# A change to a kernel

A Trainium2 kernel in Tile. Each change is traced through the code before it is run; then its result is given, and at the end why.

## The inputs

From the reference program:

~~~python
D_MODEL = 1024
BATCH = 1
SEQ = 256
DEPTH = 1
POOL_WINDOWS = (2, 4, 8, 16)
POOL_GROUPS = len(POOL_WINDOWS)
POOL_WIDTH = D_MODEL // 2
POOL_GROUP_DIM = POOL_WIDTH // POOL_GROUPS
ATTN_HEADS = 8
HEAD_DIM = 64
ATTN_WIDTH = ATTN_HEADS * HEAD_DIM
MOBA_BLOCK = 256
MOBA_TOPK = 3
MOBA_Q_CHUNK = 64
ROPE_THETA = 500000.0
ROT_DIM = HEAD_DIM // 4
N_BRANCHES = 2
IN_PROJ_WIDTH = POOL_WIDTH + 3 * ATTN_WIDTH + N_BRANCHES * D_MODEL
PEER_HEADS = 8
PEER_NKEYS = 128
PEER_EXPERTS = PEER_NKEYS * PEER_NKEYS
PEER_QDIM = 256
PEER_HALF = PEER_QDIM // 2
PEER_TOPK = 16
PEER_TOKEN_CHUNK = 128
EPS = 1e-6
NEG = -1e30
CHUNK = 64
N_HEADS_A = 8
N_HEADS_B = 8
D_A = N_HEADS_A * HEAD_DIM
D_B = N_HEADS_B * HEAD_DIM
D_MIX = D_A + D_B
N_LEFT_CHUNKS = 8
BAND_CHUNKS = N_LEFT_CHUNKS + 1
REL_CLIP = 128
Q_BLOCK = 128
D_FF = 2816
CONV_WIDTH = 3
LN_EPS = 1e-5
DEEPNORM_ALPHA = (2.0 * DEPTH) ** 0.25
DEEPNORM_BETA = (8.0 * DEPTH) ** -0.25
PROJ_COLS = 3 * D_A + N_HEADS_A + 3 * D_B
def setup_inputs(seed=0):
    out = dict(first_inputs(seed))
    for name, value in second_inputs(seed + 1).items():
        if name != "x":
            out[name + "_2"] = value
    return out
def setup_inputs(seed=0):
    import zlib
    import numpy as np
    out = dict(_drawn_inputs(seed))
    spreads = {}
    factors = {'b_ada': 4.549,
     'norm_mix_g': 8.0,
     'pool_scale': 3.049,
     'norm_ffn_g': 18.483,
     'norm_final_g': 2.731,
     'b_forget_2': 37.784,
     'rel_bias_2': 3.541,
     'ln1_b_2': 2.828,
     'conv_b_2': 6.493,
     'ln2_b_2': 2.839}
    for name, (base, spread) in spreads.items():
        noise = np.random.default_rng([zlib.crc32(name.encode()), seed]).standard_normal(out[name].shape)
        drawn = base * np.exp(spread * noise) if base else spread * noise
        out[name] = __import__('jax').numpy.asarray(drawn.astype(out[name].dtype))
    for name, factor in factors.items():
        out[name] = (out[name] * factor).astype(out[name].dtype)
    return out
~~~

## The kernel

This version passes the check below. Parts that the changes do not touch are left out, as marked.

~~~python
from contextlib import ExitStack
import concourse.bass as bass
import concourse.tile as tile
from concourse import mybir
from concourse._compat import with_exitstack
F32 = mybir.dt.float32
F32R = mybir.dt.float32r
I32 = mybir.dt.int32
U32 = mybir.dt.uint32
AF = mybir.ActivationFunctionType
OP = mybir.AluOpType
AX = mybir.AxisListType
T, D = 256, 1024
KC = D // 128
NKEY = 128
NH, K = 8, 16
BIG = 1e30
EPS = 1e-6
LN_EPS = 1e-5
ALPHA = 2.0 ** 0.25
D_FF = 2816
FC = D_FF // 128
class Weights:
    def __init__(self, nc, pool, blocks, raw_ahead, split_ahead):
        self.nc, self.pool, self.blocks = nc, pool, blocks
        self.raw_ahead, self.split_ahead = raw_ahead, split_ahead
        self.raw, self.parts, self.ring, self.n_raw, self.n_split = {}, {}, set(), 0, 0
        self.limit, self.queue = len(blocks), nc.sync
    def _tile(self, i, tag, dt, bufs):
        a, b = self.blocks[i][1]
        t = self.pool.tile([128, 1056], dt, tag=tag, name=tag, bufs=bufs)
        return t[:, :a * b].rearrange("p (a b) -> p a b", a=a)
    def _split(self, i):
        raw = self.raw[i]
        if not self.blocks[i][2]:
            self.parts[i] = raw
            return
        hi = self._tile(i, "hi", F32R, self.split_ahead)
        lo = self._tile(i, "lo", F32R, self.split_ahead)
        self.nc.scalar.copy(hi, raw)
        self.nc.vector.tensor_tensor(lo, raw, hi.bitcast(F32), op=OP.subtract)
        self.parts[i] = (hi, lo)
        self.ring.discard(i)
    def place(self, i, t):
        a, b = self.blocks[i][1]
        self.raw[i] = t[:, :a * b].rearrange("p (a b) -> p a b", a=a)
        self.queue.dma_start(self.raw[i], self.blocks[i][0])
    def prefetch(self, upto=None):
        upto = min(len(self.blocks) if upto is None else upto, self.limit)
        while self.n_raw < upto and (self.n_raw in self.raw or len(self.ring) < self.raw_ahead):
            i = self.n_raw
            if i not in self.raw:
                self.raw[i] = self._tile(i, "raw", F32, self.raw_ahead)
                self.queue.dma_start(self.raw[i], self.blocks[i][0])
                self.ring.add(i)
            self.n_raw += 1
    def ensure(self, first, upto):
        self.ring = {i for i in self.ring if i >= first}
        self.prefetch()
        while self.n_split < min(upto, self.n_raw):
            self._split(self.n_split)
            self.n_split += 1
            self.prefetch()
    def get(self, i, ahead=None):
        self.ensure(i, i + (ahead or self.split_ahead))
        return self.parts.pop(i)
class Steps:
    def __init__(self, *gens):
        self.gens = list(gens)
    def run(self, n=1):
        for _ in range(n):
            while self.gens:
                try:
                    next(self.gens[0])
                    break
                except StopIteration:
                    self.gens.pop(0)
    def drain(self):
        while self.gens:
            self.run()
@with_exitstack
def fused_blocks_kernel(ctx: ExitStack, tc: tile.TileContext, a, out: bass.AP):
    nc = tc.nc
    ctx.enter_context(tc.manual_schedule())
    const = ctx.enter_context(tc.tile_pool(name="const", bufs=1))
    big = ctx.enter_context(tc.tile_pool(name="big", bufs=1))
    wpool = ctx.enter_context(tc.tile_pool(name="wpool", bufs=1))
    ps = ctx.enter_context(tc.tile_pool(name="ps", bufs=1, space=bass.MemoryType.PSUM))
    def slot(tag, name, dt=F32):
        return big.tile([128, 2048], dt, tag=tag, name=name)
    def slot3(tag, name, a_, dt=F32):
        return slot(tag, name, dt).rearrange("p (a b) -> p a b", a=a_)
    mm_pool = []
    def open_mm():
        mm_es = ExitStack()
        mm_pool[:] = [mm_es, mm_es.enter_context(tc.tile_pool(name="mm", bufs=2, space=bass.MemoryType.PSUM))]
    def close_mm():
        mm_pool[0].close()
    def mm_tile():
        return mm_pool[1].tile([128, 512], F32, tag="mm", name="mm")
    def aux_tile(name="aux"):
        return ps.tile([128, 512], F32, tag="aux", name=name, bufs=2)
    def mm3(o, lh, ll, rh, rl, first, last):
        nc.tensor.matmul(o, lh, rh, start=first, stop=False)
        nc.tensor.matmul(o, lh, rl, start=False, stop=False)
        nc.tensor.matmul(o, ll, rh, start=False, stop=last)
    def split(hi, lo, src):
        nc.scalar.copy(hi, src)
        nc.vector.tensor_tensor(lo, src, hi.bitcast(F32), op=OP.subtract)
    blocks, W = [], {}
    def block(src, shape, do_split=True):
        blocks.append((src, shape, do_split))
        return len(blocks) - 1
    def cols(key, w, c0, n):
        src = w[:, c0:c0 + n].rearrange("(k p) f -> p k f", p=128)
        W[key] = [block(src[:, k:k + 4], (4, n)) for k in range(0, w.shape[0] // 128, 4)]
    def add_dot(n):
        W["dot", n] = block(a["w_ada_t"][n * 128:(n + 1) * 128].rearrange("p (o f) -> p o f", o=1), (1, 1024), False)
    def add_ada(g, kc, half):
        c0 = g * 2048 + half * 1024
        W["ada", g, kc, half] = block(a["w_ada"][0][kc * 128:(kc + 1) * 128, c0:c0 + 1024]
                                      .rearrange("p (o f) -> p o f", o=2), (2, 512), False)
    def in_block(j, g):
        src = a["w_in"][0][g * 512:(g + 1) * 512, j * 256:(j + 1) * 256].rearrange("(k p) f -> p k f", p=128)
        W.setdefault(("in", j), []).append(block(src, (4, 256)))
    FIRST = (2, 3, 4, 5)
    for g in range(2):
        for kc in range(4 * g, 4 * g + 4):
            add_dot(8 + kc)
            add_dot(kc)
        for j in FIRST:
            in_block(j, g)
    later = [(g, kc, half) for g in (1, 2) for kc in range(KC) for half in range(2)]
    for j in (6, 7, 0, 1, 8, 9, 10, 11, 12, 13, 14, 15):
        for g in range(2):
            in_block(j, g)
            add_ada(*later.pop(0))
    for j in range(4):
        for key, name in (("bp", "w_branch_pool"), ("ba", "w_branch_attn")):
            cols((key, j), a[name][0], j * 256, 256)
            add_ada(*later.pop(0))
    for j in range(4):
        cols(("out", j), a["w_out"][0], j * 256, 256)
    for j in range(8):
        cols(("wq", j), a["peer_wq"][0], j * 256, 256)
    in2_order = [1544, 2056, 2568, 1800, 2312, 2824, 256, 768, 1280, 0, 512, 1024]
    for c0 in in2_order:
        cols(("in2", c0), a["w_in_2"][0], c0, 264 if c0 == 1280 else 256)
    w_out2 = a["w_out_2"][0].rearrange("(k p) f -> p k f", p=128)
    for g in (1, 0):
        for j in range(4):
            W["out2", g, j] = block(w_out2[:, 4 * g:4 * g + 4, j * 256:(j + 1) * 256], (4, 256))
    w_up, w_down = a["w_up_2"][0], a["w_down_2"][0]
    for j in range(FC // 2 + 1):
        if j < FC // 2:
            cols(("up", j, 0), w_up, j * 256, 256)
            cols(("up", j, 1), w_up, D_FF + j * 256, 256)
        if j > 0:
            for kc in (2 * j - 2, 2 * j - 1):
                W["down", kc] = block(w_down[kc * 128:(kc + 1) * 128].rearrange("p (o f) -> p o f", o=1), (1, 1024))
    ws = Weights(nc, wpool, blocks, 7, 4)
    wq_blocks = [i for j in range(8) for i in W["wq", j]]
    def place(tag, first):
        t = slot3(tag, "wq" + tag, 2)
        for n in range(2):
            ws.place(wq_blocks[first + n], t[:, n])
    side, ada_side = [Steps()], [Steps()]
    def ends(outs, i, kc, n):
        return kc == 0 and i == 0, kc == n - 1 and i == len(outs) - 1
    def token_major(key, acts, outs, steps=(1, 1), shared=True):
        n = len(W[key]) * 4
        for g, i in enumerate(W[key]):
            w = ws.get(i)
            for t, o in enumerate(outs):
                ts = slice(t * 128, (t + 1) * 128)
                for k in range(4):
                    kc = 4 * g + k
                    h, l = acts(kc)
                    mm3(o, h[:, ts], l[:, ts], w[0][:, k, :], w[1][:, k, :], *(ends(outs, t, kc, n) if shared else (kc == 0, kc == n - 1)))
            ada_side[0].run()
            side[0].run(steps[g])
    def feature_major(key, acts, outs, steps=(1, 1)):
        n = len(W[key]) * 4
        for g, i in enumerate(W[key]):
            w = ws.get(i)
            for f, o in enumerate(outs):
                fs = slice(f * 128, (f + 1) * 128)
                for k in range(4):
                    kc = 4 * g + k
                    h, l = acts(kc)
                    mm3(o, w[0][:, k, fs], w[1][:, k, fs], h, l, *ends(outs, f, kc, n))
            ada_side[0].run()
            side[0].run(steps[g])
    def parts(hi, lo):
        return lambda kc: (hi[:, kc, :], lo[:, kc, :])
    def halves(o):
        return [o[:, 0:256], o[:, 256:512]]
    def pair3(o):
        return o.rearrange("p (c t) -> p c t", c=2)
    c_col = const.tile([128, 2, KC], F32, name="c_col")
    nc.sync.dma_start(c_col[:, 0], a["c_t"])
    ada_buf = slot3("A", "ada_buf", 2)
    c_all, ada_out = ada_buf[:, 0], ada_buf[:, 1]
    nc.sync.dma_start(c_all, a["c"].to_broadcast([128, D]))
    xT = slot3("B", "xT", KC)
    nc.sync.dma_start(xT, a["x_t"])
    vcol = const.tile([128, 76], F32, name="vcol")
    nc.sync.dma_start(vcol, a["cols1"])
    ws.prefetch(6)
    ident = const.tile([128, 128], F32, name="ident")
    nc.scalar.dma_start(ident, a["ident"])
    es = ExitStack()
    tmp = es.enter_context(tc.tile_pool(name="tmp1", bufs=2))
    pp = es.enter_context(tc.tile_pool(name="pp1", bufs=1, space=bass.MemoryType.PSUM))
    open_mm()
    ones = const.tile([128, 128], F32, name="ones")
    nc.vector.memset(ones, 1.0)
    eps_t = const.tile([128, 2], F32, name="eps_t")
# ... lines 219 to 223 left out
    G_MIX, P_SCALE, G_FFN, G_FIN = 48, 56, 60, 68
    modc = const.tile([128, 48], F32, name="modc")
    def square_sums(o, sq, dcs):
        for dc in dcs:
            for t in range(2):
                nc.tensor.matmul(o[:, t:t + 1], sq[:, dc, t * 128:(t + 1) * 128], ones[:, 0:1],
                                 start=dc == 0 and t == 0, stop=dc == KC - 1 and t == 1)
    def rstd_rows(o, rstd):
        nc.scalar.activation(rstd, o[:, 0:2], AF.Sqrt, bias=eps_t[:, 0:1], scale=1.0 / D)
        nc.vector.reciprocal(rstd, rstd)
        rows = o[:, 128:384]
        for t in range(2):
            nc.tensor.matmul(rows[:, t * 128:(t + 1) * 128], rstd[:, t:t + 1].to_broadcast([128, 128]), ident,
                             start=t == 0, stop=t == 1)
        return rows
    def softmax(tmp, neg):
        mn = tmp.tile([128, 2], F32, tag="mn", name="mn")
        sm = tmp.tile([128, 2], F32, tag="sm", name="sm")
        p = tmp.tile([128, 384], F32, tag="p", name="p", bufs=3)
        cs = (slice(0, 128), slice(128, 384))
        for i, s in enumerate(cs):
            nc.vector.tensor_reduce(mn[:, i:i + 1], neg[:, s], axis=AX.X, op=OP.min)
        for i, s in enumerate(cs):
            nc.scalar.activation(p[:, s], neg[:, s], AF.Exp, bias=mn[:, i:i + 1], scale=-1.0,
                                 accum_out=sm[:, i:i + 1])
        nc.vector.reciprocal(sm, sm)
        for i, s in enumerate(cs):
            nc.vector.tensor_scalar(p[:, s], p[:, s], sm[:, i:i + 1], None, op0=OP.mult)
        return p
    def attention(pp, tmp, qT, kT, v, logits, y_hi, y_lo, heads=range(8)):
        p, pts, yp = {}, {}, {}
        for i in range(8 + 3):
            if 0 <= i - 2 < 8:
                h = heads[i - 2]
                pt = pp.tile([128, 384], F32, tag="s", name="pt", bufs=2)
                for n in range(3):
                    nc.tensor.transpose(pt[:, n * 128:(n + 1) * 128], p[h][:, n * 128:(n + 1) * 128], ident)
                pts[h] = tmp.tile([128, 384], F32, tag="pts", name="pts")
                nc.scalar.copy(pts[h], pt)
            if 0 <= i - 3 < 8:
                h = heads[i - 3]
                c, b = h // 2, 64 * (h % 2)
                if b == 0:
                    yp[c] = pp.tile([128, 256], F32, tag="y", name="yp", bufs=1)
                vs, tp = slice(h * 64, (h + 1) * 64), (0, b)
                nc.tensor.matmul(yp[c][b:b + 64, 0:256], v[:, 0, vs], pts[h][:, 0:256], start=True, stop=False,
                                 tile_position=tp)
# ... lines 271 to 274 left out
            if i < 8:
                h = heads[i]
                c, b = h // 2, 64 * (h % 2)
                sc = pp.tile([128, 384], F32, tag="s", name="sc", bufs=2)
# ... lines 279 to 284 left out
                neg = tmp.tile([128, 384], F32, tag="neg", name="neg")
                logits.finish(h, neg, sc)
                p[h] = softmax(tmp, neg)
            yield
    sq = slot3("E", "sq", KC)
    rstd = const.tile([128, 2], F32, name="rstd")
    nc.scalar.activation(sq, xT, AF.Square)
    xn = slot3("F", "xn", KC)
    def mod_dot(n):
        w = ws.get(W["dot", n], 1)
        nc.vector.scalar_tensor_tensor(ada_out, w[:, 0], 1.0, c_all, op0=OP.mult, op1=OP.mult, accum_out=modc[:, n:n + 1])
    mod_row = {}
    def modulation():
        for g in (1, 2):
            mp = pp.tile([128, 512], F32, tag="o", name="mp")
            for kc in range(KC):
                for half in range(2):
                    w = ws.get(W["ada", g, kc, half])
                    for n in range(2):
                        j = 2 * half + n
                        nc.tensor.matmul(mp[32 * j:32 * j + 32, :], c_rep[:, kc, :], w[:, n, :],
                                         start=kc == 0, stop=kc == KC - 1, tile_position=(0, 32 * j))
                    if (kc, half) == (KC - 1, 1):
                        mod_row[g] = tmp.tile([128, 512], F32, tag="modrow", name="modrow", bufs=1)
                        nc.vector.tensor_copy(mod_row[g], mp)
                    if (g, kc, half) == (2, 1, 0):
                        mod_columns(1)
                    yield
    def mod_columns(g):
        mt = aux_tile("mt")
        for b in range(4):
            nc.tensor.transpose(mt[:, b * 128:(b + 1) * 128], mod_row[g][:, b * 128:(b + 1) * 128], ident)
        v = mt.rearrange("p (b j r) -> p j b r", b=4, j=4)[:, :, :, 0]
        s = slice(16 * g, 16 * g + 16)
        nc.vector.tensor_tensor(modc[:, s].rearrange("p (j b) -> p j b", j=4), v,
                                vcol[:, s].rearrange("p (j b) -> p j b", j=4), op=OP.add)
    A1 = const.tile([128, KC], F32, name="A1")
    def subtract(lo, full, hi):
        nc.vector.tensor_tensor(lo, full, hi.bitcast(F32), op=OP.subtract)
    def affine_split(his, los, fulls, srcs, scales, biases, between=None):
        last = None
        for hi, lo, f, src, scale, bias in zip(his, los, fulls, srcs, scales, biases):
            nc.scalar.activation(hi, src, AF.Identity, bias=bias, scale=scale)
            nc.vector.tensor_scalar(f, src, scale, bias, op0=OP.mult, op1=OP.add)
            if last:
                subtract(*last)
            last = (lo, f, hi)
            if between:
                next(between, None)
        subtract(*last)
    def blocks_of(t):
        return [t[:, kc, :] for kc in range(KC)]
    def columns(t, c0=0):
        return [t[:, c0 + kc:c0 + kc + 1] for kc in range(KC)]
    hh, hl = slot3("C", "hh", KC, F32R), slot3("D", "hl", KC, F32R)
    full = (tmp.tile([128, 256], F32, tag="mtmp", name="mtmp", bufs=3) for _ in range(KC))
    qk = slot3("G", "qk", 8)
    qT, kT = qk[:, 0:4, :], qk[:, 4:8, :]
    uv = slot3("H", "uv", 4)
    utok, vtok = uv[:, 0:2, :], uv[:, 2:4, :]
    h_parts = parts(hh, hl)
    qk_ps = [mm_tile(), mm_tile()] + [pp.tile([128, 512], F32, tag=tag, name="qk_ps") for tag in ("o", "y")]
    raws = {}
    def rope(j):
        rp = aux_tile("rp")
        nc.tensor.matmul(rp, rot, raws[j], start=True, stop=True)
        t = tmp.tile([128, 2, 256], F32, tag="rtmp", name="rtmp")
        nc.vector.tensor_tensor(t, pair3(rp), cs[:, 1:2, :].to_broadcast([128, 2, 256]), op=OP.mult)
        dst = qk[:, 2 * (j - 2):2 * (j - 2) + 2, :]
        nc.vector.tensor_tensor(dst, pair3(raws[j]), cs[:, 0:1, :].to_broadcast([128, 2, 256]), op=OP.mult)
        nc.vector.tensor_tensor(dst, dst, t, op=OP.add)
    for g in range(2):
        ks = slice(4 * g, 4 * g + 4)
        for kc in range(4 * g, 4 * g + 4):
            mod_dot(8 + kc)
            mod_dot(kc)
            if kc == 2:
                sq_ps = aux_tile()
                square_sums(sq_ps, sq, range(KC))
                rs = rstd_rows(sq_ps, rstd)
            if kc in (3, 4):
                nc.vector.tensor_tensor(xn[:, ks], xT[:, ks], rs[:, None, :].to_broadcast([128, 4, 256]), op=OP.mult)
        for c0 in (4 * g, 8 + 4 * g):
            nc.vector.tensor_tensor(modc[:, c0:c0 + 4], modc[:, c0:c0 + 4], vcol[:, c0:c0 + 4], op=OP.add)
        nc.vector.scalar_tensor_tensor(A1[:, ks], modc[:, 8 + 4 * g:12 + 4 * g], 1.0,
                                       vcol[:, G_MIX + 4 * g:G_MIX + 4 * g + 4], op0=OP.add, op1=OP.mult)
        affine_split(blocks_of(hh)[ks], blocks_of(hl)[ks], full, blocks_of(xn)[ks], columns(A1)[ks], columns(modc)[ks],
                     (ws.ensure(W["in", FIRST[0]][g], W["in", FIRST[0]][g] + n) for n in (0, 1, 1, 2)))
        if g == 0:
            rot = tmp.tile([128, 128], F32, name="rot", bufs=1)
            nc.scalar.dma_start(rot, a["rot"])
            cs = tmp.tile([128, 2, 256], F32, name="cs", bufs=1)
            nc.scalar.dma_start(cs, a["rope"])
        for j, o in zip(FIRST, qk_ps):
            w = ws.get(W["in", j][g])
            for f, of in enumerate(halves(o)):
                fs = slice(f * 128, (f + 1) * 128)
                for k in range(4):
                    kc = 4 * g + k
                    mm3(of, w[0][:, k, fs], w[1][:, k, fs], *h_parts(kc), *ends(halves(o), f, kc, KC))
            if g == 1:
                if j > FIRST[0]:
                    rope(j - 1)
                raws[j] = tmp.tile([128, 512], F32, tag="qraw", name="qraw")
                nc.scalar.activation(raws[j], o, AF.Copy, scale=-0.125 if j < 4 else 1.0)
    rope(FIRST[-1])
    cmask = const.tile([128, 384], F32, name="cmask")
    nc.sync.dma_start(cmask, a["cmask"])
    band = slot("K", "band")[:, :1536].rearrange("p (g f) -> p g f", g=4)
    nc.sync.dma_start(band, a["band"])
    pw = tmp.tile([128, 4, 128], F32, name="pw", bufs=1)
    nc.sync.dma_start(pw, a["pool_w"][0].rearrange("g i o -> i g o"))
    keyT = slot3("L", "keyT", 16)
    nc.sync.dma_start(keyT, a["keys_t"])
    nc.vector.tensor_tensor(c_col[:, 0], c_col[:, 0], c_col[:, 1], op=OP.mult)
    c_rep = const.tile([128, KC, 32], F32, name="c_rep")
    nc.vector.tensor_copy(c_rep, c_col[:, 0, :, None].to_broadcast([128, KC, 32]))
    ada_side[0] = Steps(modulation())
    def token_block(j, dst):
        o = mm_tile()
        token_major(("in", j), h_parts, halves(o))
        c0 = (j % 2) * 256
        nc.scalar.copy(dst[:, :, c0:c0 + 256], pair3(o))
    token_block(6, vtok)
    token_block(7, vtok)
    class CausalLogits:
        add = None
        @staticmethod
        def finish(h, neg, sc):
            nc.vector.tensor_tensor(neg, sc, cmask, op=OP.add)
    def two_parts(tag, name):
        t = slot3(tag, name, 8, F32R)
        return t[:, 0:4, :], t[:, 4:8, :]
    yh, yl = two_parts("I", "y_moba")
    poh, pol = two_parts("J", "y_pool")
    def pool_steps():
        df = {}
        for i in range(5):
            if i > 0:
                g = i - 1
                o = aux_tile("pl2")
                nc.tensor.matmul(o[:, :256], pw[:, g, :], df[g], start=True, stop=True)
                m = tmp.tile([128, 256], F32, tag="pm", name="pm")
                nc.scalar.activation(m, o[:, :256], AF.Copy, scale=vcol[:, P_SCALE + g:P_SCALE + g + 1])
                split(poh[:, g, :], pol[:, g, :], m)
            if i < 4:
                gs = slice(i * 128, (i + 1) * 128)
                o = aux_tile("pl")
                nc.tensor.matmul(o[:, 0:256], utok[:, 0, gs], band[:, i, 0:256], start=True, stop=False)
                nc.tensor.matmul(o[:, 128:256], utok[:, 1, gs], band[:, i, 256:384], start=False, stop=True)
                df[i] = tmp.tile([128, 256], F32, tag="df", name="df")
                nc.scalar.copy(df[i], o[:, :256])
            yield
    side[0] = Steps(attention(pp, tmp, qT, kT, vtok, CausalLogits, yh, yl), pool_steps())
    token_block(0, utok)
    token_block(1, utok)
    gate = [slot3("E", "gate_p", KC), slot3("F", "gate_a", KC)]
    for j in range(8, 16):
        o = mm_tile()
        feature_major(("in", j), h_parts, halves(o))
        fc, b = (2 * (j - 8)) % 8, (j - 8) // 4
        if j == 11:
            nc.scalar.activation(gate[0][:, 0:6], gate[0][:, 0:6], AF.Sigmoid)
        nc.scalar.activation(gate[b][:, fc:fc + 2, :], pair3(o), AF.Copy if j < 11 else AF.Sigmoid)
    side[0].drain()
    warm = const.tile([128, 1], F32, name="warm")
    nc.scalar.activation(warm, eps_t[:, 0:1], AF.Sqrt)
    place("G", 2)
    place("K", 11)
    mh, ml = slot3("C", "mh", KC, F32R), slot3("D", "ml", KC, F32R)
    for j in range(4):
        m = []
        for n, (key, y) in enumerate((("bp", parts(poh, pol)), ("ba", parts(yh, yl)))):
            o = mm_tile()
            feature_major((key, j), y, halves(o))
            t = tmp.tile([128, 2, 256], F32, tag=f"m{n}", name=f"m{n}")
            nc.vector.tensor_tensor(t, pair3(o), gate[n][:, 2 * j:2 * j + 2], op=OP.mult)
            m.append(t)
        nc.vector.tensor_tensor(m[0], m[0], m[1], op=OP.add)
        split(mh[:, 2 * j:2 * j + 2, :], ml[:, 2 * j:2 * j + 2, :], m[0])
    mod_columns(2)
    A2 = const.tile([128, KC], F32, name="A2")
    nc.vector.scalar_tensor_tensor(A2, modc[:, 32:40], 1.0, vcol[:, G_FFN:G_FFN + 8], op0=OP.add, op1=OP.mult)
    place("J", 4)
    sq2 = slot3("E", "sq2", KC)
    xa = slot3("A", "xa", KC)
    sq_ps = pp.tile([128, 512], F32, tag="y", name="sq_ps2")
    for j in range(4):
        o = mm_tile()
        feature_major(("out", j), parts(mh, ml), halves(o))
        if j:
            square_sums(sq_ps, sq2, (2 * j - 2, 2 * j - 1))
        for f in range(2):
            dc = 2 * j + f
            nc.vector.scalar_tensor_tensor(xT[:, dc, :], o[:, f * 256:(f + 1) * 256], modc[:, 16 + dc:17 + dc],
                                           xT[:, dc, :], op0=OP.mult, op1=OP.add)
            nc.scalar.activation(sq2[:, dc, :], xT[:, dc, :], AF.Square)
            nc.scalar.activation(xa[:, dc, :], xT[:, dc, :], AF.Copy, scale=A2[:, dc:dc + 1])
    square_sums(sq_ps, sq2, (6, 7))
    rs = rstd_rows(sq_ps, rstd)
    h2h, h2l = slot3("C", "h2h", KC, F32R), slot3("D", "h2l", KC, F32R)
    h2T = slot3("F", "h2T", KC)
    rs_sb = tmp.tile([128, 256], F32, name="rs_sb", bufs=1)
    nc.scalar.copy(rs_sb, rs)
    shift2 = columns(modc, 24)
    def h2_rest(kc):
        nc.vector.scalar_tensor_tensor(h2l[:, kc, :], xa[:, kc, :], shift2[kc], h2h[:, kc, :].bitcast(F32),
                                       op0=OP.add, op1=OP.subtract)
    for kc in (2, 4, 6):
        nc.gpsimd.tensor_tensor(xa[:, kc, :], xa[:, kc, :], rs_sb, op=OP.mult)
    for kc in range(KC):
        if kc not in (2, 4, 6):
            nc.vector.tensor_tensor(xa[:, kc, :], xa[:, kc, :], rs, op=OP.mult)
        nc.scalar.activation(h2h[:, kc, :], xa[:, kc, :], AF.Identity, bias=shift2[kc])
        if kc:
            h2_rest(kc - 1)
    h2_rest(KC - 1)
    close_mm()
    es.close()
    es = ExitStack()
    pp = es.enter_context(tc.tile_pool(name="pp2", bufs=1, space=bass.MemoryType.PSUM))
    open_mm()
    kp = es.enter_context(tc.tile_pool(name="kp", bufs=2))
    iota16 = const.tile([128, 16], F32, name="iota16")
    nc.gpsimd.iota(iota16, pattern=[[1, 16]], base=0, channel_multiplier=0, allow_small_or_imprecise_dtypes=True)
    scores, experts, gsm = {}, {}, {}
    def queries(h):
        o = mm_tile()
        for g, i in enumerate(W["wq", h]):
            w = ws.get(i, 2 if h == 0 else None)
            for f in range(2):
                fs = slice(f * 128, (f + 1) * 128)
                for k in range(4):
                    kc = 4 * g + k
                    mm3(o[:, f * 256:(f + 1) * 256], w[0][:, k, fs], w[1][:, k, fs], h2h[:, kc, :], h2l[:, kc, :],
                        kc == 0 and f == 0, kc == KC - 1 and f == 1)
            if g == 0:
                yield
        qv = kp.tile([128, 512], F32, tag="qv", name="qv")
        nc.scalar.copy(qv, o)
        yield
        sp = aux_tile("sp")
        for t in range(2):
            for f in range(2):
                nc.tensor.matmul(sp[:, (2 * t + f) * 128:(2 * t + f + 1) * 128],
                                 qv[:, f * 256 + t * 128:f * 256 + t * 128 + 128], keyT[:, 2 * h + f, :],
                                 start=True, stop=True)
        scores[h] = kp.tile([128, 4, 128], F32, tag="scores", name="scores", bufs=8)
        nc.scalar.copy(scores[h], sp.rearrange("p (a b) -> p a b", a=4))
        yield
    def top16(vals, idx, src, scratch):
        nc.vector.max(vals[:, 0:8], src)
        nc.vector.max_index(idx[:, 0:8], vals[:, 0:8], src)
        yield
        nc.vector.match_replace(scratch, vals[:, 0:8], src, -3e38)
        nc.vector.max(vals[:, 8:16], scratch)
        nc.vector.max_index(idx[:, 8:16], vals[:, 8:16], scratch)
        yield
    def topk(t, h):
        s = scores[h][:, 2 * t:2 * t + 2]
        sv = kp.tile([128, 2, K], F32, tag="sv", name="sv")
        si = kp.tile([128, 2, K], U32, tag="si", name="si")
        cv = kp.tile([128, K], F32, tag="cv", name="cv")
        ci = kp.tile([128, K], U32, tag="ci", name="ci")
        scr = kp.tile([128, 256], F32, tag="scr", name="scr", bufs=1)
        for i in range(2):
            yield from top16(sv[:, i], si[:, i], s[:, i], scr[:, :128])
        cand = kp.tile([128, K, K], F32, tag="cand", name="cand", bufs=1)
        nc.vector.tensor_tensor(cand, sv[:, 0, :, None].to_broadcast([128, K, K]),
                                sv[:, 1, None, :].to_broadcast([128, K, K]), op=OP.add)
        flat = cand.rearrange("p a b -> p (a b)")
        sif = kp.tile([128, 2, K], F32, tag="sif", name="sif")
        nc.vector.tensor_copy(sif, si)
        rc = kp.tile([128, 2, K], U32, tag="rc", name="rc")
        rcf = kp.tile([128, 2, K], F32, tag="rcf", name="rcf")
        sel = kp.tile([128, 2, K], F32, tag="sel", name="sel")
        ex = kp.tile([128, K], I32, tag="ex", name="ex", bufs=3)
        experts[t, h] = ex
        def select(k0, n):
            ks = slice(k0, k0 + n)
            nc.vector.tensor_single_scalar(rc[:, 0, ks], ci[:, ks], 4, op=OP.logical_shift_right)
            nc.vector.tensor_single_scalar(rc[:, 1, ks], ci[:, ks], 15, op=OP.bitwise_and)
            nc.vector.tensor_copy(rcf[:, :, ks], rc[:, :, ks])
            yield
            for f in range(2):
                eq = kp.tile([128, K, K], F32, tag="eq", name="eq", bufs=1)
                e = eq[:, 0:n]
                nc.vector.tensor_tensor(e, rcf[:, f, ks, None].to_broadcast([128, n, K]),
                                        iota16[:, None, :].to_broadcast([128, n, K]), op=OP.is_equal)
                nc.vector.tensor_tensor(e, e, sif[:, f, None, :].to_broadcast([128, n, K]), op=OP.mult)
                nc.vector.tensor_reduce(sel[:, f, ks], e, axis=AX.X, op=OP.add)
                yield
            nc.vector.scalar_tensor_tensor(ex[:, ks], sel[:, 0, ks], float(NKEY), sel[:, 1, ks], op0=OP.mult, op1=OP.add)
        best = top16(cv, ci, flat, scr)
        if (t, h) == (0, 0):
            next(best)
            yield from select(0, 8)
            yield
            yield from best
            yield from select(8, 8)
        else:
            yield from best
            yield from select(0, 16)
        ng = kp.tile([128, 1], F32, tag="ng", name="ng")
        nc.vector.tensor_single_scalar(ng, cv[:, 0:1], -1.0, op=OP.mult)
        g = kp.tile([128, K], F32, tag="g", name="g", bufs=3)
        sm = kp.tile([128, 1], F32, tag="gs", name="gs")
        nc.scalar.activation(g, cv, AF.Exp, bias=ng, accum_out=sm)
        nc.vector.reciprocal(sm, sm)
        nc.vector.tensor_scalar(g, g, sm, None, op0=OP.mult)
        gsm[t, h] = g
        yield
    def token_rows(o, src, t, c0, n):
        for i in range(n):
            nc.tensor.transpose(o[:, i * 128:(i + 1) * 128], src[:, c0 + i, t * 128:(t + 1) * 128], ident)
    tags = {"u": ["E", "H", "I"], "v": ["A", "G", "J"]}
    tables = {"u": a["peer_u"][0], "v": a["peer_v"][0]}
    counts, rows = {"u": 0, "v": 0}, {}
    def gather(kind, unit, k):
        if k % 2 == 0:
            rows[kind] = slot3(tags[kind][counts[kind] % 3], kind + "rows", 2)
            counts[kind] += 1
        g = rows[kind][:, k % 2, :]
        nc.gpsimd.indirect_dma_start(out=g, out_offset=None, in_=tables[kind],
                                     in_offset=bass.IndirectOffsetOnAxis(ap=experts[unit][:, k:k + 1], axis=0))
        return g
    st = const.tile([128, 4], F32, name="st")
    def finish_tile(t, acc):
        y = slot3("F", "y_peer", 2)
        for n in range(2):
            s = slice(n * 512, (n + 1) * 512)
            x1 = aux_tile()
            token_rows(x1, xT, t, 4 * n, 4)
            nc.vector.tensor_tensor(y[:, 0, s], acc[:, s], gate2[:, s], op=OP.mult)
            nc.vector.tensor_tensor(y[:, 1, s], y[:, 0, s], x1, op=OP.add)
            nc.scalar.activation(y[:, 0, s], y[:, 1, s], AF.Square, accum_out=st[:, n:n + 1])
        nc.vector.tensor_tensor(st[:, 2:3], st[:, 0:1], st[:, 1:2], op=OP.add)
        nc.scalar.activation(st[:, 3:4], st[:, 2:3], AF.Sqrt, bias=eps_t[:, 0:1], scale=1.0 / D)
        nc.vector.reciprocal(st[:, 3:4], st[:, 3:4])
        for n in range(2):
            s = slice(n * 512, (n + 1) * 512)
            nc.vector.scalar_tensor_tensor(xin[:, t, s], y[:, 1, s], st[:, 3:4], gfin[:, s], op0=OP.mult, op1=OP.mult)
        for n in range(2):
# ... lines 628 to 633 left out
    first_in2 = W["in2", in2_order[0]][0]
    ws.limit = first_in2 + 2
    Steps(queries(0)).drain()
    for kc in range(KC):
        nc.scalar.activation(h2T[:, kc, :], xa[:, kc, :], AF.Identity, bias=shift2[kc])
    h2rows = pp.tile([128, 1024], F32, tag="h2", name="h2rows")
# ... lines 640 to 642 left out
    dot = kp.tile([128, 1024], F32, tag="dot", name="dot", bufs=1)
    more_queries = Steps(*(queries(h) for h in range(1, NH)))
    units = [(t, h) for t in range(2) for h in range(NH)]
    HK = K // 2
# ... lines 647 to 649 left out
    for n, run in enumerate(runs + [None]):
        prev = runs[n - 1] if n else None
        if run:
            unit, half = run
            after = units[n // 2 + 1] if n // 2 + 1 < len(units) else None
            if half == 0:
                act = kp.tile([128, K], F32, tag="act", name="act")
                if after and n:
                    next_topk = Steps(topk(*after))
            if n == 14:
                close_mm()
                pp_rows = es.enter_context(tc.tile_pool(name="pp_rows", bufs=1, space=bass.MemoryType.PSUM))
                h2rows_1 = pp_rows.tile([128, 1024], F32, name="h2rows_1")
# ... lines 663 to 676 left out
        if prev and prev[0][1] == 0 and prev[1] == 0:
            acc = pp.tile([128, 1024], F32, tag="acc", name="acc")
        for k in range(HK):
# ... lines 680 to 689 left out
            if prev:
                dg = kp.tile([128, 128], F32, tag="dg", name="dg", bufs=3)
                nc.scalar.activation(dg, ident, AF.Copy, scale=wgts[prev][:, k:k + 1])
                for c in range(2):
                    s = slice(c * 512, (c + 1) * 512)
                    nc.tensor.matmul(acc[:, s], dg, v[:, s], start=prev == ((prev[0][0], 0), 0) and k == 0,
                                     stop=prev == ((prev[0][0], NH - 1), 1) and k == HK - 1)
        if not run:
            ws.limit, ws.queue = len(blocks), nc.gpsimd
            ws.prefetch()
            ws.queue = nc.sync
        if run:
            if half == 1:
                next_topk.drain()
            w = kp.tile([128, HK], F32, tag="wgt", name="wgt")
            ks = slice(half * HK, (half + 1) * HK)
            nc.scalar.activation(w, act[:, ks], AF.Gelu)
            nc.vector.tensor_tensor(w, w, gsm[unit][:, ks], op=OP.mult)
# ... lines 708 to 716 left out
    pp = es.enter_context(tc.tile_pool(name="pp3", bufs=1, space=bass.MemoryType.PSUM))
    open_mm()
    fp = es.enter_context(tc.tile_pool(name="fp", bufs=2))
    def to_features(src, hi, lo, scale, bias):
        tiles = [mm_tile(), aux_tile(), mm_tile(), aux_tile()]
        for kc in range(KC):
            for t in range(2):
                nc.tensor.transpose(tiles[kc // 2][:, (kc % 2) * 256 + t * 128:(kc % 2) * 256 + (t + 1) * 128],
                                    src[:, t, kc * 128:(kc + 1) * 128], ident)
        full = (fp.tile([128, 256], F32, tag="feat", name="feat", bufs=3) for _ in range(KC))
        affine_split(blocks_of(hi), blocks_of(lo), full, [o for t in tiles for o in halves(t)], columns(scale),
                     columns(bias))
    biases = [slot(tag, "bias")[:, :1536].rearrange("p (h s) -> p h s", h=4) for tag in "AF"]
    for i in range(2):
        nc.sync.dma_start(biases[i], a["bias"][:, 4 * i:4 * i + 4])
    tri = fp.tile([128, 128], F32, name="tri", bufs=1)
    nc.sync.dma_start(tri, a["tri"])
    bfg = fp.tile([128, 8], F32, name="bfg", bufs=1)
    nc.sync.dma_start(bfg, a["b_forget_2"].to_broadcast([128, 8]))
    col2 = const.tile([128, 192], F32, name="col2")
# ... lines 737 to 745 left out
    ftok = fp.tile([128, 2, 8], F32, name="ftok", bufs=1)
    lf = fp.tile([128, 2, 8], F32, name="lf", bufs=1)
    ncum = fp.tile([128, 2, 8], F32, name="ncum", bufs=1)
    x_parts = parts(xh, xl)
    def features2(c0, dst, scale, steps=(0, 0)):
        o = mm_tile()
        feature_major(("in2", c0), x_parts, halves(o), steps)
        nc.scalar.activation(dst, pair3(o), AF.Copy, scale=scale)
    def tokens2(c0, dst, steps=(0, 0)):
        o = mm_tile()
        token_major(("in2", c0), x_parts, halves(o), steps)
        nc.scalar.copy(dst, pair3(o))
    class FoxLogits:
        @staticmethod
        def add(h, o, i):
            l0 = lf[:, 0, h:h + 1].to_broadcast([128, 128])
            if i == 0:
                nc.tensor.matmul(o, l0, tri, start=False, stop=True)
            else:
                l1 = lf[:, 1, h:h + 1].to_broadcast([128, 128])
                nc.tensor.matmul(o[:, 0:128], l0, tri, start=False, stop=False)
                nc.tensor.matmul(o[:, 128:256], l0, ones, start=False, stop=False)
                nc.tensor.matmul(o[:, 128:256], l1, tri, start=False, stop=True)
        @staticmethod
        def finish(h, neg, sc):
            for i, s in enumerate((slice(0, 128), slice(128, 384))):
                nc.vector.scalar_tensor_tensor(neg[:, s], sc[:, s], ncum[:, i, h:h + 1], cmask[:, s],
                                               op0=OP.add, op1=OP.add)
# ... lines 774 to 776 left out
        def finish(h, neg, sc):
            nc.vector.tensor_tensor(neg, sc, biases[h // 4][:, h % 4], op=OP.subtract)
            nc.vector.memset(neg[0:64, 64:128], BIG)
            nc.vector.memset(neg[0:64, 320:384], BIG)
# ... lines 781 to 794 left out
    sp_ = fp.tile([128, 2, 8], F32, name="sp_", bufs=1)
# ... lines 796 to 802 left out
    def cum_steps():
        o = aux_tile()
        nc.tensor.matmul(o[:, 0:8], tri, lf[:, 0], start=True, stop=True)
        nc.tensor.matmul(o[:, 8:16], ones, lf[:, 0], start=True, stop=False)
        nc.tensor.matmul(o[:, 8:16], tri, lf[:, 1], start=False, stop=True)
        nc.scalar.activation(ncum, o[:, 0:16].rearrange("p (t h) -> p t h", t=2), AF.Copy, scale=-1.0)
        yield
    side[0] = Steps(cum_steps(), attention(pp, fp, qka[:, 0:4], qka[:, 4:8], va, FoxLogits, yah, yal,
                                           heads=(4, 5, 6, 7, 0, 1, 2, 3)))
# ... lines 812 to 815 left out
    def out2(g, j, y, order=(0, 1, 2, 3)):
        w = ws.get(W["out2", g, j])
        for t in range(2):
            ts = slice(t * 128, (t + 1) * 128)
            for k in order:
                h, l = y(k)
                mm3(mixed[j][:, t * 256:(t + 1) * 256], h[:, ts], l[:, ts], w[0][:, k, :], w[1][:, k, :],
                    g == 1 and k == order[0] and t == 0, g == 0 and k == order[-1] and t == 1)
# ... lines 824 to 831 left out
    def row_stats(fp, bs):
        mv = fp.tile([128, 4], F32, tag="mv", name="mv")
        nc.vector.bn_aggr(mv[:, 0:2], bs.rearrange("p a b -> p (a b)"))
        nc.scalar.activation(mv[:, 2:3], mv[:, 1:2], AF.Sqrt, bias=eps_t[:, 1:2])
        nc.vector.reciprocal(mv[:, 2:3], mv[:, 2:3])
        nc.vector.scalar_tensor_tensor(mv[:, 3:4], mv[:, 0:1], -1.0, mv[:, 2:3], op0=OP.mult, op1=OP.mult)
        return mv
    def gain_bias(x, gb):
        nc.vector.tensor_tensor(x, x, gb[:, 0], op=OP.mult)
        nc.vector.tensor_tensor(x, x, gb[:, 1], op=OP.add)
    r1 = slot3("E", "r1", 2)
    bs = fp.tile([128, 2, 4, 6], F32, name="bs", bufs=1)
    nc.scalar.activation(warm, eps_t[:, 0:1], AF.Sqrt)
    for j in range(4):
        out2(0, j, parts(yah, yal), (2, 3, 0, 1))
        s = slice(j * 256, (j + 1) * 256)
        for t in range(2):
            nc.vector.scalar_tensor_tensor(r1[:, t, s], xin[:, t, s], ALPHA, mixed[j][:, t * 256:(t + 1) * 256],
# ... lines 850 to 862 left out
    pp = es.enter_context(tc.tile_pool(name="pp4", bufs=1, space=bass.MemoryType.PSUM))
    open_mm()
    fp = es.enter_context(tc.tile_pool(name="fp4", bufs=2))
    down = [pp.tile([128, 1024], F32, tag=f"down{t}", name=f"down{t}") for t in range(2)]
    def conv(o, c, tag):
        u = fp.tile([128, 2, 256], F32, tag=tag, name=tag)
        for f in range(2):
            src, dst = o[:, f * 256:(f + 1) * 256], u[:, f, :]
            nc.scalar.activation(dst, src, AF.Identity, bias=ccol[:, 3, c + f:c + f + 1],
                                 scale=ccol[:, 2, c + f:c + f + 1])
            for n in (1, 2):
                nc.vector.scalar_tensor_tensor(dst[:, n:], src[:, :256 - n], ccol[:, 2 - n, c + f:c + f + 1],
                                               dst[:, n:], op0=OP.mult, op1=OP.add)
        return u
    x2_parts = parts(xh2, xl2)
    y = {}
    def down_proj(kc, w, tiles=(0, 1)):
        yh_, yl_ = y[kc // 2]
        for t in tiles:
            ts = slice((kc % 2) * 256 + t * 128, (kc % 2) * 256 + (t + 1) * 128)
            for n in range(2):
                ns = slice(n * 512, (n + 1) * 512)
                mm3(down[t][:, ns], yh_[:, ts], yl_[:, ts], w[0][:, 0, ns], w[1][:, 0, ns], kc == 0, kc == FC - 1)
    for j in range(FC // 2 + 1):
# ... lines 887 to 892 left out
        if j > 0:
            if j < FC // 2:
                for kc in (2 * j - 2, 2 * j - 1):
                    down_proj(kc, ws.get(W["down", kc]))
            else:
                w = [ws.get(W["down", kc]) for kc in (2 * j - 2, 2 * j - 1)]
                for t in range(2):
                    for i in range(2):
                        down_proj(2 * j - 2 + i, w[i], (t,))
        if j < FC // 2:
            nc.scalar.activation(us[1], us[1], AF.Gelu_apprx_tanh)
            nc.vector.tensor_tensor(us[0], us[0], us[1], op=OP.mult)
            y[j] = [fp.tile([128, 512], F32R, tag=n, name=n) for n in ("yh", "yl")]
# ... lines 906 to 908 left out
    bs = fp.tile([128, 2, 2, 6], F32, name="bs", bufs=1)
    nc.scalar.activation(warm, eps_t[:, 0:1], AF.Sqrt)
    for t in range(2):
        for n in range(2):
            s = slice(n * 512, (n + 1) * 512)
            nc.vector.scalar_tensor_tensor(r2[:, t, s], xm[:, t, s], ALPHA, down[t][:, s], op0=OP.mult, op1=OP.add)
            nc.vector.bn_stats(bs[:, t, n], r2[:, t, s])
        mv = row_stats(fp, bs[:, t])
        for n in range(2):
            s = slice(n * 512, (n + 1) * 512)
            nc.vector.scalar_tensor_tensor(r2[:, t, s], r2[:, t, s], mv[:, 0:1], lnp[1][:, 0, s],
                                           op0=OP.subtract, op1=OP.mult)
# ... lines 921 to 925 left out
_NAMES = ["c", "w_ada", "w_in", "pool_w", "w_branch_pool", "w_branch_attn", "w_out", "peer_wq", "peer_u", "peer_v", "w_in_2", "b_forget_2", "w_out_2", "ln1_g_2", "ln1_b_2", "w_up_2",
          "w_down_2", "ln2_g_2", "ln2_b_2"]
def _constants(np):
    c = {"ident": np.eye(128, dtype=np.float32)}
    rot = np.zeros((128, 128), np.float32)
    for b in (0, 64):
        for i in range(8):
            rot[b + 8 + i, b + i] = -1.0
            rot[b + i, b + 8 + i] = 1.0
    c["rot"] = rot
    half = 8
    inv = np.float32(500000.0) ** (-np.arange(half, dtype=np.float32) / np.float32(half))
# ... lines 938 to 948 left out
    c["tri"] = (q <= k).astype(np.float32)
    band = np.zeros((128, 4, 384), np.float32)
    for g, w in enumerate((2, 4, 8, 16)):
        full = np.zeros((T, T), np.float32)
        for t in range(T):
            lo = max(t + 1 - w, 0)
            full[lo:t + 1, t] = np.float32(1.0) / np.float32(min(t + 1, w))
            full[t, t] -= np.float32(1.0)
        band[:, g, 0:256] = full[0:128]
        band[:, g, 256:384] = full[128:256, 128:256]
    c["band"] = band
    return c
def kernel(**inputs):
    import numpy as np
    import concourse.bacc as _bacc
    import concourse.tile as _tile
    from concourse import mybir as _mybir
    from concourse.bass_utils import run_bass_kernel_spmd as _run
    arrays = {n: np.ascontiguousarray(inputs[n]) for n in _NAMES}
    arrays["cols1"] = np.ascontiguousarray(np.concatenate([np.ravel(inputs[n]) for n in (
# ... lines 969 to 982 left out
    aps = {n: nc.dram_tensor(f"in_{n}_dram", v.shape, _mybir.dt.from_np(v.dtype), kind="ExternalInput").ap()
           for n, v in arrays.items()}
    o = nc.dram_tensor("out_0_dram", (1, T, D), _mybir.dt.from_np(np.dtype("float32")), kind="ExternalOutput").ap()
# ... lines 986 to 990 left out
~~~

## The check

Each version is built for the chip and then run in the instruction-level simulator with its race detector on. The run must end, and the outputs must be finite and agree with the reference within bounds. A version can fail by a data race, a semaphore race, a deadlock, NaN or inf, wrong values, a read of memory that it has not written, or a refusal by the build. The simulator fills memory that was never written with NaN and refuses most reads of bytes that still belong to an earlier tile. Tile gives a tile its slot at its first write; tiles of one tag take their slots in the order in which the code first writes them, while other ready work may be reordered; a deadlock over slots is found when the kernel is built.

## Change 1, to the kernel above

~~~diff
--- before.py
+++ after.py
@@ -158,7 +158,7 @@
         if j > 0:
             for kc in (2 * j - 2, 2 * j - 1):
                 W["down", kc] = block(w_down[kc * 128:(kc + 1) * 128].rearrange("p (o f) -> p o f", o=1), (1, 1024))
-    ws = Weights(nc, wpool, blocks, 7, 4)
+    ws = Weights(nc, wpool, blocks, 7, 6)
     wq_blocks = [i for j in range(8) for i in W["wq", j]]
     def place(tag, first):
         t = slot3(tag, "wq" + tag, 2)
@@ -371,9 +371,9 @@
         affine_split(blocks_of(hh)[ks], blocks_of(hl)[ks], full, blocks_of(xn)[ks], columns(A1)[ks], columns(modc)[ks],
                      (ws.ensure(W["in", FIRST[0]][g], W["in", FIRST[0]][g] + n) for n in (0, 1, 1, 2)))
         if g == 0:
-            rot = tmp.tile([128, 128], F32, name="rot", bufs=1)
+            rope_c = slot("J", "rope_c")
+            rot, cs = rope_c[:, 0:128], rope_c[:, 512:1024].rearrange("p (a b) -> p a b", a=2)
             nc.scalar.dma_start(rot, a["rot"])
-            cs = tmp.tile([128, 2, 256], F32, name="cs", bufs=1)
             nc.scalar.dma_start(cs, a["rope"])
         for j, o in zip(FIRST, qk_ps):
             w = ws.get(W["in", j][g])
@@ -385,14 +385,14 @@
             if g == 1:
                 if j > FIRST[0]:
                     rope(j - 1)
-                raws[j] = tmp.tile([128, 512], F32, tag="qraw", name="qraw")
+                raws[j] = tmp.tile([128, 2, 256], F32, tag="qraw", name="qraw").rearrange("p a b -> p (a b)")
                 nc.scalar.activation(raws[j], o, AF.Copy, scale=-0.125 if j < 4 else 1.0)
     rope(FIRST[-1])
     cmask = const.tile([128, 384], F32, name="cmask")
     nc.sync.dma_start(cmask, a["cmask"])
-    band = slot("K", "band")[:, :1536].rearrange("p (g f) -> p g f", g=4)
+    pool_c = slot("K", "pool_c")
+    band, pw = (pool_c[:, c].rearrange("p (g f) -> p g f", g=4) for c in (slice(0, 1536), slice(1536, 2048)))
     nc.sync.dma_start(band, a["band"])
-    pw = tmp.tile([128, 4, 128], F32, name="pw", bufs=1)
     nc.sync.dma_start(pw, a["pool_w"][0].rearrange("g i o -> i g o"))
     keyT = slot3("L", "keyT", 16)
     nc.sync.dma_start(keyT, a["keys_t"])
@@ -457,7 +457,7 @@
         for n, (key, y) in enumerate((("bp", parts(poh, pol)), ("ba", parts(yh, yl)))):
             o = mm_tile()
             feature_major((key, j), y, halves(o))
-            t = tmp.tile([128, 2, 256], F32, tag=f"m{n}", name=f"m{n}")
+            t = tmp.tile([128, 2, 256], F32, tag=("rtmp", "qraw")[n], name=f"m{n}")
             nc.vector.tensor_tensor(t, pair3(o), gate[n][:, 2 * j:2 * j + 2], op=OP.mult)
             m.append(t)
         nc.vector.tensor_tensor(m[0], m[0], m[1], op=OP.add)
@@ -484,7 +484,7 @@
     rs = rstd_rows(sq_ps, rstd)
     h2h, h2l = slot3("C", "h2h", KC, F32R), slot3("D", "h2l", KC, F32R)
     h2T = slot3("F", "h2T", KC)
-    rs_sb = tmp.tile([128, 256], F32, name="rs_sb", bufs=1)
+    rs_sb = tmp.tile([128, 256], F32, tag="mtmp", name="rs_sb", bufs=3)
     nc.scalar.copy(rs_sb, rs)
     shift2 = columns(modc, 24)
     def h2_rest(kc):
@@ -520,7 +520,7 @@
                         kc == 0 and f == 0, kc == KC - 1 and f == 1)
             if g == 0:
                 yield
-        qv = kp.tile([128, 512], F32, tag="qv", name="qv")
+        qv = kp.tile([128, 512], F32, tag="qv", name="qv", bufs=1)
         nc.scalar.copy(qv, o)
         yield
         sp = aux_tile("sp")
@@ -546,16 +546,16 @@
         si = kp.tile([128, 2, K], U32, tag="si", name="si")
         cv = kp.tile([128, K], F32, tag="cv", name="cv")
         ci = kp.tile([128, K], U32, tag="ci", name="ci")
-        scr = kp.tile([128, 256], F32, tag="scr", name="scr", bufs=1)
+        scr = kp.tile([128, 128], F32, tag="scr", name="scr", bufs=1)
         for i in range(2):
-            yield from top16(sv[:, i], si[:, i], s[:, i], scr[:, :128])
+            yield from top16(sv[:, i], si[:, i], s[:, i], scr)
         cand = kp.tile([128, K, K], F32, tag="cand", name="cand", bufs=1)
         nc.vector.tensor_tensor(cand, sv[:, 0, :, None].to_broadcast([128, K, K]),
                                 sv[:, 1, None, :].to_broadcast([128, K, K]), op=OP.add)
         flat = cand.rearrange("p a b -> p (a b)")
         sif = kp.tile([128, 2, K], F32, tag="sif", name="sif")
         nc.vector.tensor_copy(sif, si)
-        rc = kp.tile([128, 2, K], U32, tag="rc", name="rc")
+        rc = kp.tile([128, 2, K], U32, tag="rc", name="rc", bufs=1)
         rcf = kp.tile([128, 2, K], F32, tag="rcf", name="rcf")
         sel = kp.tile([128, 2, K], F32, tag="sel", name="sel")
         ex = kp.tile([128, K], I32, tag="ex", name="ex", bufs=3)
@@ -575,7 +575,7 @@
                 nc.vector.tensor_reduce(sel[:, f, ks], e, axis=AX.X, op=OP.add)
                 yield
             nc.vector.scalar_tensor_tensor(ex[:, ks], sel[:, 0, ks], float(NKEY), sel[:, 1, ks], op0=OP.mult, op1=OP.add)
-        best = top16(cv, ci, flat, scr)
+        best = top16(cv, ci, flat, flat)
         if (t, h) == (0, 0):
             next(best)
             yield from select(0, 8)
~~~

### Trace

1. The hunks, in the diff's order.
 - `Weights(..., 7, 6)`: tags `hi` and `lo` go from 4 to 6 slots of 4224 B, and every default `get` splits two blocks further ahead.
 - `rot` and `cs` move from the tmp pool to columns 0:128 and 512:1024 of big tag J.
 - `raws[j]` becomes a `[128, 2, 256]` tile viewed flat; tag `qraw` is unchanged.
 - `band` and `pw` share one K tile (columns 0:1536 and 1536:2048).
 - `m0` and `m1` use tags `rtmp` and `qraw`.
 - `rs_sb` joins tag `mtmp`, 3 slots.
 - `qv` goes to 1 slot, `scr` to 128 columns, `rc` to 1 slot.
 - The candidate `top16` uses `flat` as its own scratch.

2. Space. Growth is 2·2·4224 = 16896 B. Big: 12 tags A to L at 8192 = 98304. Wpool: 7·4224 + 12·4224 = 80256. Printed const tiles, padded to 32 B: c_col 64, vcol 320, ident 512, ones 512, eps_t 32, modc 192, rstd 32, A1 32, cmask 1536, c_rep 1024, warm 32, A2 32, iota16 64, st 32, col2 768 = 5184. Base: 183744 B.

3. Tmp phase: p 4608, pts 3072, neg 3072, modrow 2048, mtmp 3072, rtmp 4096, qraw 4096, pm 2048, df 2048, mn and sm 128 = 28288. The total is 212032. The Trainium skill gives about 208 KiB usable, about 212,800 B, which leaves about 800 B.

4. Kp phase: scores 16384, dot 4096, qv 2048, dg 1536, cand 1024, eq 1024, scr 512, sv, si, sif, rcf and sel 256 each (1280), rc 128, cv and ci 256, ex and g 384, ng and gs 128, act 128, wgt 64 = 28992. The total is 212736, about 100 B under the limit. Without the trims (2048 + 512 + 128) it would be 215424, over. The printed tiles fit. Lines 219 to 223, 640 to 642 and 663 to 689 could hold another small tile; that is unseen and remains a risk. The fp phases print less than this.

5. J as `rope_c`. The writers are the two scalar-queue DMAs, to disjoint columns; the readers are `rope(j)`, the last being `rope(FIRST[-1])`. The next J tile is `y_pool`, first written by `split(poh...)` inside `side[0]`, which is created after that call. Its first write waits for the release of `rope_c`, all of whose readers are already in the code above. Does anything read columns 128:512? Nothing printed does. `rot` is 128×128 and `cs` is 2×256, as before.

6. K as `pool_c`. `pw` is 512 columns as (4, 128), matching `[128, 4, 128]`. Both halves are written by sync DMAs and read by `pool_steps`. The last `pw` read is at i = 4, one step after the last `band` read. `place("K", 11)` follows `side[0].drain()`, so that reader precedes the new write.

7. Shared tmp tags. `rtmp` has four rope tiles, then four m0 tiles; `qraw` has four raws, then four m1 tiles; all are 2048 B with 2 slots. Trip j = 0 of the branch loop needs slots whose last readers are in the rope calls, before it. Trip j = 2 takes the slots of j = 0, read by the add and by `split`, before it. `pair3(raws[j])` and the matmul still see 512 columns. For `rs_sb`: `zip` stops at `his` before drawing a further `full`, so exactly eight `mtmp` tiles precede it, all read inside `affine_split`.

8. `hi` and `lo` with 6 slots. `get(i)` splits up to i+5, so unread pairs are at most i..i+5, six. Can an earlier `get` still have its reads ahead? The token, feature, `queries` and `out2` loops emit their matmuls before the next `get`. The last down pair calls `get` twice before its matmuls, but no block lies beyond it to split. No slot cycle there.

9. Raw ring, where ada blocks alternate with split blocks. At `get(i)` with i an ada block, the ring holds i, i+2, i+4 and then i+6..i+9, seven. Every raw tile outside the ring has its split or its matmul already in the code, because `ring.discard` follows the split and `i >= first` drops only blocks below the current `get`. A seventh tile therefore has a slot freed by earlier code.

10. Does the greater lookahead pass a block that `place` is about to supply? At `place("G", 2)` and `place("K", 11)`, 16 branch and ada blocks and 8 out blocks still separate the position from wq0, which is too far. `place("J", 4)` comes after the last ada block, call it a. Out is a+1..a+8, wq0 is a+9, wq4 is a+13. With 4 ahead the ring was a, a+4..a+9, so wq4 was not loaded. With 6 ahead, `get(a)` splits through a+5; the ring is a, a+6..a+10 (six), the placed a+11 and a+12 pass freely, and a+13 is loaded into a raw tile as the seventh.

11. Following that: `place` then sets `self.raw[a+13]` to the J view and issues a second DMA of the same source. n_split is a+6, so the split of a+13 comes later and reads J. The raw tile already loaded is written and never read, and its ring entry goes when a+13 is split. wq5 (a+14) was stopped by the full ring and is then found in `raw`. The split at `get(a+8)` reaches a+13, after the J DMA in the code. The cost is one redundant DMA; the values are right.

12. J's placed tile must lose its readers before `vrows` takes J. wq4 is now split earlier than before and wq5 no later, so that order only gains. The PEER limit `first_in2 + 2` bounds the splits as before, and the two early in2 pairs fit in six slots.

13. `qv` with one slot: `more_queries` runs the heads one after another, and the key matmuls of head h are emitted before the copy for h+1. `rc` with one slot is used by one `topk` up to its copy into `rcf`; for unit (0, 0) the same tile serves both `select` calls. `scr`, already one slot, required one `topk` to finish its `best` before the next wrote it.

14. In-place candidates. First half: `max` and `max_index` read `flat`, then yield. Second half: `match_replace(flat, vals, flat, -3e38)`, then `max` and `max_index` on the replaced values. `max_index` for ranks 0 to 7 has finished with the originals. `select(0, 8)` between the halves touches `ci`, `sif`, `rc` and `eq`, not `cand`. Input and output are the same addresses, so the port-1 hazard of partial overlap that the Trainium skill describes does not arise. `scr` at 128 columns covers `s[:, i]`.

15. Weighing. No ordering fault or wrong value was found. The riskiest new access is the split of wq4, loaded twice; `self.raw[i] = t[:, :a * b]...` in `place`, ahead of the split, closes it. The remaining doubt is the margin of about 100 B against unseen tiles, which would show as a build refusal. The forecast is a pass.

Verdict before the run: it passes the check (chance of passing: 77 in 100).

### Result

The version passed the check.

## Why change 1 passed

A near version deadlocked:

~~~text
DeadlockException: Deadlock detected!
Tile raw_2433 (needed by I-2434, InstDMACopy from kernel.py::54) is waiting for a slot of tag 'raw' (without tag= or offset=, a tile's tag is its name) of pool 'wpool' (bufs=7); all of that tag's slots are held by raw_1976, raw_1982, raw_2012, raw_2049, raw_2079, raw_2120, raw_2217.
Tile eq_2408 (needed by I-2409, InstTensorTensor from kernel.py::572) is waiting for a slot of tag 'scr' of pool 'kp' (bufs=1); all of that tag's slots are held by scr_2384.
If the tiles on a line above must be live at the same time, raise bufs= for their tag or give some of them another tag.
  line 986, in kernel: with _tile.TileContext(nc) as tc:
~~~

From that version to this one:

~~~diff
--- before.py
+++ after.py
@@ -547,7 +547,7 @@
         cv = kp.tile([128, K], F32, tag="cv", name="cv")
         ci = kp.tile([128, K], U32, tag="ci", name="ci")
-        scr = kp.tile([128, 256], F32, tag="scr", name="scr", bufs=1)
+        scr = kp.tile([128, 128], F32, tag="scr", name="scr", bufs=1)
         for i in range(2):
-            yield from top16(sv[:, i], si[:, i], s[:, i], scr[:, :128])
+            yield from top16(sv[:, i], si[:, i], s[:, i], scr)
         cand = kp.tile([128, K, K], F32, tag="cand", name="cand", bufs=1)
         nc.vector.tensor_tensor(cand, sv[:, 0, :, None].to_broadcast([128, K, K]),
@@ -556,5 +556,5 @@
         sif = kp.tile([128, 2, K], F32, tag="sif", name="sif")
         nc.vector.tensor_copy(sif, si)
-        rc = kp.tile([128, 2, K], U32, tag="rc", name="rc")
+        rc = kp.tile([128, 2, K], U32, tag="rc", name="rc", bufs=1)
         rcf = kp.tile([128, 2, K], F32, tag="rcf", name="rcf")
         sel = kp.tile([128, 2, K], F32, tag="sel", name="sel")
@@ -568,6 +568,6 @@
             yield
             for f in range(2):
-                eq = kp.tile([128, 256], F32, tag="scr", name="eq", bufs=1)
-                e = eq.rearrange("p (a b) -> p a b", a=K)[:, 0:n]
+                eq = kp.tile([128, K, K], F32, tag="eq", name="eq", bufs=1)
+                e = eq[:, 0:n]
                 nc.vector.tensor_tensor(e, rcf[:, f, ks, None].to_broadcast([128, n, K]),
                                         iota16[:, None, :].to_broadcast([128, n, K]), op=OP.is_equal)
@@ -576,5 +576,5 @@
                 yield
             nc.vector.scalar_tensor_tensor(ex[:, ks], sel[:, 0, ks], float(NKEY), sel[:, 1, ks], op0=OP.mult, op1=OP.add)
-        best = top16(cv, ci, flat, scr)
+        best = top16(cv, ci, flat, flat)
         if (t, h) == (0, 0):
             next(best)
~~~

The easiest place to break is the candidate top-16 of unit (0, 0). There `next(best)` runs the first half, `yield from select(0, 8)` writes `eq` tiles, and only then does `yield from best` run `match_replace`, which writes the scratch.

In this version the scratch is `flat`, a view of `cand`: `best = top16(cv, ci, flat, flat)`. So the last use of `scr` precedes `select`, and `eq` has a tag of its own.

The near version passed `scr` to `best` and put `eq` under `tag="scr"` with `bufs=1`. The first `eq` write then needs the slot of `scr`, whose remaining uses come later in the code, in the second half of `best`. The message names this wait: `eq_2408` waits for tag 'scr', held by `scr_2384`. The rule comes from the code and the message: under `tc.manual_schedule()`, a one-slot tag cannot go to a new tile while code after that tile's first write on the same engine still uses the old one.

The `raw_2433` line is likely a consequence: splits queued behind the blocked vector work would keep the raw tiles held. The message does not state that link.

The kernel before the change also passed `scr` to `best`; the separate tag `eq` protected it. So the separate tag alone is enough to break this cycle when `scr` has 256 columns. The in-place scratch alone should break it too, but that is not run. The 128-column `scr` cannot be the scratch of the candidate top-16 in any case, since `flat` has 256 columns; the in-place scratch is what this version uses instead.

On a chip. No chip run of this version is shown, and a pass in the simulator leaves that open.

The trace in hindsight. Step 14 decided it, with step 13: `select(0, 8)` between the halves touches `eq` and not `cand`, and the scratch is `cand` itself, so no one-slot tag is wanted by both. The totals in steps 2 to 4 recount to 183744, 212032 and 212736 B, and the double load of wq4 in steps 10 and 11 follows from the ring. The pass settles the doubt in step 4 that the left-out lines might exceed the remaining space, and the redundant DMA of step 11 in the simulator. Steps 3 and 4 rested partly on those left-out lines.

To carry over. When scratch tiles are merged or trimmed in code built from generators, check whether a tile of a one-slot tag is used again after a resumed generator while another tile of that tag is first written in between.
